# A change to a kernel

A Trainium2 kernel in Tile. Each change is traced through the code before it is run; then its result is given, and at the end why.

## The inputs

From the reference program:

~~~python
D_MODEL = 1024
BATCH = 1
SEQ = 256
DEPTH = 1
N_HEADS = 16
HEAD_DIM = D_MODEL // N_HEADS
D_FF = ((8 * D_MODEL // 3 + 255) // 256) * 256
CONV_WIDTH = 3
N_MIXERS = 2
MOBA_BLOCK = 256
MOBA_TOPK = 3
MOBA_QCHUNK = 32
SB_QBLOCK = 128
REL_BUCKETS = 32
REL_MAX_DIST = 128
NORM_EPS = 1e-6
NEG = -1e30
kernel_name = "moba_stickbreaking_convffn_hybrid"
_drawn_inputs = setup_inputs
def setup_inputs(seed: int = 0) -> dict:
    key = jax.random.key(seed)
    ks = jax.random.split(key, 12)
    D, F = D_MODEL, D_FF
    f32 = jnp.float32
    return {
        "x": jax.random.normal(ks[0], (BATCH, SEQ, D), f32),
        "attn_norm": 1.0 + 0.02 * jax.random.normal(ks[1], (DEPTH, D), f32),
        "w_qkv": jax.random.normal(ks[2], (DEPTH, D, 3 * D), f32) * D ** -0.5,
        "w_o": jax.random.normal(ks[3], (DEPTH, D, D), f32) * D ** -0.5,
        "rel_bias": 0.5 * jax.random.normal(ks[4], (N_HEADS, REL_BUCKETS), f32),
        "ffn_norm": 1.0 + 0.02 * jax.random.normal(ks[5], (DEPTH, D), f32),
        "w_up": jax.random.normal(ks[6], (DEPTH, D, 2 * F), f32) * D ** -0.5,
        "conv_w": jax.random.normal(ks[7], (DEPTH, CONV_WIDTH, 2 * F), f32) * CONV_WIDTH ** -0.5,
        "conv_b": 0.02 * jax.random.normal(ks[8], (DEPTH, 2 * F), f32),
        "w_down": jax.random.normal(ks[9], (DEPTH, F, D), f32) * F ** -0.5,
        "final_norm": 1.0 + 0.02 * jax.random.normal(ks[10], (D,), f32),
    }
def setup_inputs(seed=0):
    import zlib
    import numpy as np
    out = dict(_drawn_inputs(seed))
    spreads = {}
    factors = {'attn_norm': 7.05, 'ffn_norm': 3.673, 'conv_b': 3.938, 'final_norm': 2.917}
    for name, (base, spread) in spreads.items():
        noise = np.random.default_rng([zlib.crc32(name.encode()), seed]).standard_normal(out[name].shape)
        drawn = base * np.exp(spread * noise) if base else spread * noise
        out[name] = __import__('jax').numpy.asarray(drawn.astype(out[name].dtype))
    for name, factor in factors.items():
        out[name] = (out[name] * factor).astype(out[name].dtype)
    return out
~~~

## The kernel

This version passes the check below.

~~~python
import math
from contextlib import ExitStack
import concourse.bass as bass
import concourse.tile as tile
from concourse import mybir
from concourse._compat import with_exitstack
F32 = mybir.dt.float32
F32R = mybir.dt.float32r
BF16 = mybir.dt.bfloat16
AF = mybir.ActivationFunctionType
ALU = mybir.AluOpType
P = 128
S = 256
NT = S // P
D = 1024
KD = D // P
H = 16
HD = 64
NP = H // 2
F = 2816
NF = F // P
NG = NF // 2
BUCKETS = 32
MAX_DIST = 128
EPS = 1e-6
NEG = -1e30
LGT = 384
TAIL = 3
UNITS = 10
RAWS = 4
AHEAD = 6
WARM = 6
MORE_WARM = 2
def bucket_of(d):
    exact = BUCKETS // 2
    if d < exact:
        return d
    big = exact + int(math.log(d / exact) / math.log(MAX_DIST / exact) * (BUCKETS - exact))
    return min(big, BUCKETS - 1)
@with_exitstack
def tile_block(ctx: ExitStack, tc, x, attn_norm, w_qkv, w_o, rel_bias, ffn_norm, w_up, conv_w,
               conv_b, w_down, final_norm, out):
    nc = tc.nc
    ctx.enter_context(tc.manual_schedule())
    const = ctx.enter_context(tc.tile_pool(name="const", bufs=1))
    wraw = ctx.enter_context(tc.tile_pool(name="wraw", bufs=RAWS))
    wsp = ctx.enter_context(tc.tile_pool(name="wsp", bufs=UNITS))
    act = ctx.enter_context(tc.tile_pool(name="act", bufs=1))
    small = ctx.enter_context(tc.tile_pool(name="small", bufs=2))
    dram = ctx.enter_context(tc.tile_pool(name="dram", bufs=1, space=bass.MemoryType.DRAM))
    psA = ctx.enter_context(tc.tile_pool(name="psA", bufs=4, space=bass.MemoryType.PSUM))
    psW = ctx.enter_context(tc.tile_pool(name="psW", bufs=2, space=bass.MemoryType.PSUM))
    psT = ctx.enter_context(tc.tile_pool(name="psT", bufs=2, space=bass.MemoryType.PSUM))
    def acc():
        return psA.tile([P, 512], F32, name="acc")
    def bank():
        return psW.tile([P, 512], F32, name="bank")
    def spare():
        return psT.tile([P, 512], F32, name="spare")
    def mm(o, lhsT, rhs, start, stop):
        nc.tensor.matmul(o, lhsT, rhs, start=start, stop=stop, skip_group_check=True)
    wq, wo, wu, wd = w_qkv[0], w_o[0], w_up[0], w_down[0]
    raws = {}
    def load(key):
        kind, i = key
        t = wraw.tile([P, 2048], F32, name="raw")
        if kind in ("v", "o", "d"):
            src = {"v": wq[:, 2 * D:], "o": wo, "d": wd}[kind][2 * i * P:2 * (i + 1) * P, :]
            dst, src = t.rearrange("p (k c) -> p k c", k=2), src.rearrange("(k p) c -> p k c", p=P)
        else:
            w, base = {"qc": (wq, 0), "kc": (wq, D), "gc": (wu, 0), "uc": (wu, F)}[kind]
            src = w[:, base + 256 * i:base + 256 * (i + 1)].rearrange("(k p) c -> p k c", p=P)
            dst = t.rearrange("p (k c) -> p k c", k=KD)
        if key == ("v", 0):
            load_x(0, 2 * P)
            for r in range(2):
                nc.sync.dma_start(dst[:, r, :], src[:, r, :])
            load_x(2 * P, 2 * P)
        elif key == ("v", 1):
            nc.sync.dma_start(dst[:, 0, :], src[:, 0, :])
            load_x(4 * P, 4 * P)
            nc.sync.dma_start(dst[:, 1, :], src[:, 1, :])
        else:
            nc.sync.dma_start(dst, src)
        raws[key] = t
    def parts(g):
        kind, i = g
        if kind in ("v", "o", "d"):
            t = raws[kind, i].rearrange("p (k c) -> p k c", k=2)
            return [t[:, 0, :], t[:, 1, :]]
        pair = ("qc", "kc") if kind == "qk" else ("gc", "uc")
        j = i % 2
        return [raws[n, i // 2].rearrange("p (k c) -> p k c", k=KD)[:, :, j * P:(j + 1) * P] for n in pair]
    groups = [("v", i) for i in range(4)] + [("qk", p) for p in range(NP)] + [("o", i) for i in range(4)]
    first_tail = NG - TAIL
    for j in range(NF):
        groups.append(("up", j))
        if j >= 3 and j % 2 == 1 and (j - 3) // 2 < first_tail:
            groups.append(("d", (j - 3) // 2))
    groups += [("d", i) for i in range(first_tail, NG)]
    order = []
    for kind, i in groups:
        if kind in ("v", "o", "d"):
            order.append((kind, i))
        elif i % 2 == 0:
            order += [(n, i // 2) for n in (("qc", "kc") if kind == "qk" else ("gc", "uc"))]
    place = {g: n for n, g in enumerate(groups)}
    hi, lo = {}, {}
    state = {"hi": 0, "lo": 0, "load": 0, "by": nc.vector}
    def load_next():
        if state["load"] < len(order):
            load(order[state["load"]])
            state["load"] += 1
    def split_hi():
        n, u = divmod(state["hi"], 2)
        if n >= len(groups):
            return
        state["hi"] += 1
        g = groups[n]
        src = parts(g)[u]
        hi[g, u] = wsp.tile([P, 1024], F32R, name="whi", bufs=UNITS + 1)
        h = hi[g, u].rearrange("p (k c) -> p k c", k=KD) if len(src.shape) == 3 else hi[g, u]
        nc.scalar.activation(h, src, AF.Copy)
    def split_lo():
        n, u = divmod(state["lo"], 2)
        if state["lo"] == state["hi"]:
            return
        state["lo"] += 1
        g = groups[n]
        src = parts(g)[u]
        lo[g, u] = wsp.tile([P, 1024], F32R, name="wlo", bufs=UNITS)
        h, l = hi[g, u].bitcast(F32), lo[g, u]
        if len(src.shape) == 3:
            h, l = (a.rearrange("p (k c) -> p k c", k=KD) for a in (h, l))
        state["by"].tensor_tensor(l, src, h, op=ALU.subtract)
        if u if g[0] in ("v", "o", "d") else g[1] % 2:
            load_next()
    def unit(count=1):
        for _ in range(count):
            if state["hi"] == state["lo"]:
                split_hi()
            split_hi()
            split_lo()
    def split_to(g, ahead=0):
        n = 2 * (place[g] + 1) + ahead
        unit(max(0, n - state["lo"]))
    const.tile([P, 48], F32, name="gap")
    ident = const.tile([P, P], F32, name="ident")
    nc.gpsimd.memset(ident, 0.0)
    nc.gpsimd.affine_select(out=ident, in_=ident, compare_op=ALU.not_equal, fill=1.0, base=0,
                            pattern=[[-1, P]], channel_multiplier=1)
    xs = act.tile([P, NT, D], F32, name="xs")
    xt = [xs[:, t, :] for t in range(NT)]
    def load_x(b, n):
        c = slice(b, b + n)
        nc.sync.dma_start(xs[:, :, c], x[0, :, c].rearrange("(t p) c -> p t c", p=P))
    row1 = const.tile([KD, P], F32, name="row1")
    nc.scalar.dma_start(row1, attn_norm[0].rearrange("(k p) -> k p", p=P))
    load_next()
    for _ in range(RAWS - 1):
        load_next()
    rows = const.tile([P, 2, P], F32, name="rows")
    rb = const.tile([H, BUCKETS], F32, name="rb")
    ones = const.tile([P, P], F32, name="ones")
    nc.vector.memset(ones, 1.0)
    nc.vector.memset(rows[64:, :, :], 0.0)
    ROWS = {"w0": (0, 0), "w1": (0, 2 * NF), "g2": (0, 4 * NF), "w2": (1, 0), "b": (1, 2 * NF)}
    for name, src in (("g2", ffn_norm[0]), ("b", conv_b[0]), ("w0", conv_w[0, 0]), ("w1", conv_w[0, 1]),
                      ("w2", conv_w[0, 2])):
        i, r = ROWS[name]
        n = src.shape[0] // P
        nc.sync.dma_start(rows[r:r + n, i, :], src.rearrange("(k p) -> k p", p=P))
    nc.gpsimd.dma_start(rb, rel_bias)
    minus_half = const.tile([P, 1], F32, name="minus_half")
    nc.gpsimd.memset(minus_half, -0.5)
    params = const.tile([P, 2, P], F32, name="params")
    g2 = params[:, 0, 4 * NF:4 * NF + KD]
    g1 = const.tile([P, KD], F32, name="g1")
    def first_params():
        ps = bank()
        nc.tensor.transpose(ps[:, :KD], row1, ident[:KD, :KD])
        nc.scalar.activation(g1, ps[:, :KD], AF.Copy, scale=math.sqrt(D))
    def other_params():
        ps = spare()[:, :2 * P].rearrange("p (a b) -> p a b", a=2)
        for i in range(2):
            nc.tensor.transpose(ps[:, i, :], rows[:, i, :], ident)
        nc.scalar.activation(params, ps, AF.Copy)
        nc.scalar.activation(g2, g2, AF.Copy, scale=math.sqrt(D))
    act.tile([P, 48], F32, name="skew")
    yt = act.tile([P, 2, KD, S], F32R, name="yt")
    small.tile([P, 360], F32, name="gap", bufs=1)
    stat = small.tile([P, 2, NT], F32, name="stat", bufs=1)
    def rstds():
        r = small.tile([P, NT], F32, name="rstd")
        nc.vector.scalar_tensor_tensor(r, stat[:, 0, :], D * EPS, stat[:, 1, :], op0=ALU.add, op1=ALU.add)
        nc.gpsimd.tensor_tensor(r, r, minus_half.to_broadcast([P, NT]), op=ALU.pow)
        return r
    def spread(r, ps):
        for t in range(NT):
            nc.tensor.transpose(ps[:, t * P:(t + 1) * P], r[:, t:t + 1].to_broadcast([P, P]), ident)
        return ps[:, :S]
    def flipped_rows(k, ps=None):
        ps = (bank() if ps is None else ps).rearrange("p (a b) -> p a b", a=2)
        for a in range(2):
            for t in range(NT):
                nc.tensor.transpose(ps[:, a, t * P:(t + 1) * P], xt[t][:, (k + a) * P:(k + a + 1) * P], ident)
        return ps
    def columns_hi(ps, k, g, a):
        nc.scalar.activation(yt[:, 0, k + a, :], ps[:, a, :], AF.Copy, scale=g[:, k + a:k + a + 1])
    def columns_lo(ps, k, g, a):
        nc.vector.scalar_tensor_tensor(yt[:, 1, k + a, :], ps[:, a, :], g[:, k + a:k + a + 1],
                                       yt[:, 0, k + a, :].bitcast(F32), op0=ALU.mult, op1=ALU.subtract)
    def transposed(k, g, ps=None):
        ps = flipped_rows(k, ps)
        for part in (columns_hi, columns_lo):
            for a in range(2):
                part(ps, k, g, a)
    junk = [act.tile([P, D], BF16, name=f"junk{t}") for t in range(NT)]
    warm = spare()
    def keep_warm(n):
        for _ in range(n):
            mm(warm[:, :P], ones, ones, True, True)
    keep_warm(WARM)
    first_params()
    line = const.tile([H, LGT], F32, name="line")
    nc.gpsimd.memset(line[:, S:], NEG)
    d1 = S - 1
    while d1 >= 0:
        b = bucket_of(d1)
        d0 = d1
        while d0 > 0 and bucket_of(d0 - 1) == b:
            d0 -= 1
        n = d1 - d0 + 1
        nc.gpsimd.tensor_copy(line[:, S - 1 - d1:S - 1 - d1 + n], rb[:, b:b + 1].to_broadcast([H, n]))
        d1 = d0 - 1
    line_d = dram.tile([H, LGT], F32, name="line_d")
    nc.gpsimd.dma_start(line_d, line)
    att = ctx.enter_context(ExitStack())
    ap = att.enter_context(tc.tile_pool(name="ap", bufs=1))
    vs = ap.tile([P, NT, D], F32, name="vs")
    ot = ap.tile([P, 2, NP, S], F32R, name="ot")
    ap.tile([P, 48], F32, name="skew")
    rk, rq = (ap.tile([P, S], F32, name=n) for n in ("rk", "rq"))
    nc.vector.memset(stat[:, 1, :], 0.0)
    def rows_product(accs, lhs, g, kk, chains, start, stop, border=False):
        for t in range(NT):
            halves = [half for half in range(2) if (t, half) in chains]
            a_hi, a_lo = (lhs[:, i, t * P:(t + 1) * P] for i in range(2))
            for n, (a, w) in enumerate(((a_hi, hi), (a_lo, hi), (a_hi, lo))):
                for half in halves:
                    pieces = 2 if border and (t, n, half) == (NT - 1, 2, halves[-1]) else 1
                    size = 512 // pieces
                    for b in range(0, 512, size):
                        mm(accs[t, half][:, b:b + size], a, w[g, kk][:, half * 512 + b:half * 512 + b + size],
                           start and n == 0, (stop is True or stop == (t, half)) and n == 2)
    CHAINS = [(t, half) for t in range(NT) for half in range(2)]
    accs = {c: acc() for c in CHAINS}
    HALVES = [slice(0, 512), slice(512, D)]
    g = ("v", 0)
    for u in range(2):
        hi[g, u] = wsp.tile([P, 1024], F32R, name="whi", bufs=UNITS + 1)
        lo[g, u] = wsp.tile([P, 1024], F32R, name="wlo", bufs=UNITS)
    state["hi"] = state["lo"] = 2
    def half_hi(u, half, copy):
        c = HALVES[half]
        copy(hi[g, u][:, c], parts(g)[u][:, c])
    def half_lo(u, half):
        c = HALVES[half]
        nc.vector.tensor_tensor(lo[g, u][:, c], parts(g)[u][:, c], hi[g, u][:, c].bitcast(F32), op=ALU.subtract)
    def first_products(half, w, n):
        for t in range(NT):
            mm(accs[t, half], yt[:, n, 0, t * P:(t + 1) * P], w[g, 0][:, HALVES[half]], w is hi and n == 0, False)
    ps = flipped_rows(0)
    keep_warm(MORE_WARM)
    half_hi(0, 0, nc.vector.tensor_copy)
    columns_hi(ps, 0, g1, 0)
    half_hi(0, 1, nc.scalar.copy)
    columns_lo(ps, 0, g1, 0)
    columns_hi(ps, 0, g1, 1)
    half_lo(0, 0)
    columns_lo(ps, 0, g1, 1)
    half_lo(0, 1)
    half_hi(1, 0, nc.scalar.copy)
    half_hi(1, 1, nc.vector.tensor_copy)
    for half in range(2):
        half_lo(1, half)
    for half in range(2):
        for n in range(2):
            first_products(half, hi, n)
    for half in range(2):
        first_products(half, lo, 0)
    load_next()
    for i in range(4):
        if i < 3:
            transposed(2 * i + 2, g1)
        if i == 2:
            other_params()
        for kk in range(2):
            k = 2 * i + kk
            if k:
                rows_product(accs, yt[:, :, k, :], ("v", i), kk, CHAINS, False, k == KD - 1)
        if i:
            unit(2)
        else:
            for _ in range(2):
                split_hi()
                split_lo()
        if i == 1:
            nc.scalar.activation(junk[0], xt[0], AF.Square, accum_out=stat[:, 0, 0:1])
        if i == 2:
            nc.scalar.activation(junk[1], xt[1], AF.Square, accum_out=stat[:, 0, 1:2])
            r1 = rstds()
    ps = spread(r1, bank())
    for t, half in CHAINS:
        c = slice(half * 512, (half + 1) * 512)
        if half == 0:
            nc.scalar.activation(vs[:, t, c], accs[t, half], AF.Copy, scale=r1[:, t:t + 1])
        else:
            nc.vector.tensor_scalar(vs[:, t, c], accs[t, half], r1[:, t:t + 1], None, op0=ALU.mult)
    nc.vector.tensor_copy(rk, ps)
    nc.vector.tensor_scalar(rq, rk, HD ** -0.5, None, op0=ALU.mult)
    unit(2)
    def backwards(a):
        (step, n), _ = a.ap
        return bass.AP(tensor=a.tensor, offset=a.offset + P - 1, ap=[[step, n], [P, NT], [-1, P]])
    qt, kt, sc, pt, bias, sums, turned = {}, {}, {}, {}, {}, {}, {}
    STEPS = [(0, 1), (2, 3, 4), (5, 6, 7)]
    OPENING = [step[0] for step in STEPS]
    TILES = ((slice(0, P), slice(P, S)), (slice(P, 3 * P), slice(0, S)))
    def load_bias(p):
        bias[p] = ap.tile([P, 2, S], F32, name="bias", bufs=3)
        src = bass.AP(tensor=line_d.tensor, offset=line_d.offset + 2 * p * LGT,
                      ap=[[1, P], [LGT, 2], [1, S]])
        nc.gpsimd.dma_start(bias[p], src)
    def project(p, which):
        g = ("qk", p)
        o = (spare if p in OPENING else acc)()[:, :S]
        for k in range(KD):
            w_hi, w_lo = (w[g, which][:, k * P:(k + 1) * P] for w in (hi, lo))
            mm(o, w_hi, yt[:, 0, k, :], k == 0, False)
            mm(o, w_hi, yt[:, 1, k, :], False, False)
            mm(o, w_lo, yt[:, 0, k, :], False, k == KD - 1)
        t = ap.tile([P, S], F32, name="qt" if which == 0 else "kt", bufs=3)
        if which == 0:
            nc.vector.tensor_tensor(t.rearrange("p (t q) -> p t q", t=NT), backwards(o), backwards(rq), op=ALU.mult)
            qt[p] = t
        else:
            nc.vector.tensor_tensor(t, o, rk, op=ALU.mult)
            kt[p] = t
    def weights():
        return ap.tile([P, 768], F32, name="weights", bufs=6)
    def scores(p):
        sc[p] = weights().rearrange("p (a c) -> p a c", a=2)
        m = small.tile([P, 4], F32, name="mx")
        pss = [(bank if p in OPENING else acc)() for _ in range(2)]
        for t in range(NT):
            for a, ps in enumerate(pss):
                r = slice(a * HD, (a + 1) * HD)
                mm(ps[:, t * P:(2 * t + 1) * P], qt[p][r, t * P:(t + 1) * P], kt[p][r, :(t + 1) * P], True, True)
        for a, ps in enumerate(pss):
            for t, (c, b) in enumerate(TILES):
                nc.vector.tensor_tensor_reduce(
                    out=sc[p][:, a, c], in0=ps[:, c], in1=bias[p][:, a, b], op0=ALU.add, op1=ALU.max,
                    scale=1.0, scalar=-3.0e38, accum_out=m[:, 2 * a + t:2 * a + t + 1])
        nz = small.tile([P, 8], F32, name="nz", bufs=4)
        nm, z = nz[:, :4], nz[:, 4:]
        sums[p] = z
        nc.vector.tensor_scalar(nm, m, -1.0, None, op0=ALU.mult)
        for a in range(2):
            for t, (c, _) in enumerate(TILES):
                j = slice(2 * a + t, 2 * a + t + 1)
                nc.scalar.activation(sc[p][:, a, c], sc[p][:, a, c], AF.Exp, bias=nm[:, j], accum_out=z[:, j])
    def turn(p, rz, queue=nc.sync):
        rz = rz.rearrange("p (a t) -> p a t", a=2)
        nc.vector.reciprocal(rz, sums[p].rearrange("p (a t) -> p a t", a=2))
        for t, (c, _) in enumerate(TILES):
            w = sc[p][:, :, c]
            nc.vector.tensor_tensor(w, w, rz[:, :, t:t + 1].to_broadcast([P, 2, c.stop - c.start]), op=ALU.mult)
        blocks = weights()
        nc.vector.transpose(blocks.rearrange("p (J g i) -> p g J i", J=4, g=6),
                            sc[p].rearrange("p a (c J i) -> p (a c) J i", c=3, J=4))
        turned[p] = dram.tile([P, 768], F32, name=f"turned{p}")
        for i in range(4):
            c = slice(i * 192, (i + 1) * 192)
            queue.dma_start(turned[p][:, c].rearrange("(J j) c -> j J c", J=4),
                            blocks[i * 32:(i + 1) * 32, :].rearrange("j (J c) -> j J c", J=4))
    def fetch(p):
        t = weights()
        nc.sync.dma_start(t, turned[p])
        t = t.rearrange("p (I g i) -> p g I i", I=4, g=6)
        pt[p] = [(t[:, 3 * a:3 * a + 2], t[:, 3 * a + 2]) for a in range(2)]
    def normalise(p):
        rz = small.tile([P, 4], F32, name="rz")
        nc.vector.reciprocal(rz, sums[p])
        for a in range(2):
            for t, (c, _) in enumerate(TILES):
                j = slice(2 * a + t, 2 * a + t + 1)
                nc.vector.tensor_scalar(sc[p][:, a, c], sc[p][:, a, c], rz[:, j], None, op0=ALU.mult)
    def flip(p):
        t = weights().rearrange("p (a c) -> p a c", a=2)
        for a in range(2):
            ps = spare()[:, :384]
            for c in range(3):
                c = slice(c * P, (c + 1) * P)
                nc.tensor.transpose(ps[:, c], sc[p][:, a, c], ident)
            nc.scalar.activation(t[:, a, :], ps, AF.Copy)
        pt[p] = [(t[:, a, :S], t[:, a, S:]) for a in range(2)]
    def mix(p):
        ps = (bank if p in OPENING else spare)()[:, :S]
        for i, q in ((0, slice(0, S)), (1, slice(P, S))):
            for a in range(2):
                r = slice(a * HD, (a + 1) * HD)
                v = vs[:, i, p * P + a * HD:p * P + (a + 1) * HD]
                mm(ps[r, q], v, pt[p][a][i], i == 0, i == 1)
        h, l = (ot[:, n, p, :].rearrange("p (t q) -> p t q", t=NT) for n in range(2))
        nc.scalar.activation(h, backwards(ps), AF.Copy)
        nc.vector.tensor_tensor(l, backwards(ps), h.bitcast(F32), op=ALU.subtract)
    for p in STEPS[0]:
        load_bias(p)
    last = ()
    for step in STEPS:
        if last:
            rz = bank()
            for p in step:
                load_bias(p)
        for j, p in enumerate(last):
            turn(p, rz[:, 4 * j:4 * j + 4])
            if j:
                fetch(last[j - 1])
        if last:
            fetch(last[-1])
        for j, p in enumerate(step):
            split_to(("qk", p))
            for which in range(2):
                state["by"] = nc.gpsimd if last and 2 * j + which < 3 else nc.vector
                project(p, which)
                if not (step == STEPS[1] and (j, which) == (2, 1)):
                    unit(2 if not last and which == 0 else 1)
        for p in last:
            mix(p)
        last = step[1:] + step[:1]
        for p in last:
            scores(p)
    accs = {}
    EARLY, LATE = list(range(STEPS[-1][0])), list(STEPS[-1])
    def o_part(t, half, ks):
        if (t, half) not in accs:
            accs[t, half] = acc()
        for k in ks:
            split_to(("o", k // 2))
            rows_product(accs, ot[:, :, k, :], ("o", k // 2), k % 2, [(t, half)], k == 0, k == LATE[-1],
                         (t, half, k) == (1, 1, LATE[-1]))
    state["by"] = nc.vector
    rz = bank()
    turn(last[0], rz[:, :4])
    turn(last[1], rz[:, 4:8], nc.scalar)
    fetch(last[0])
    normalise(last[2])
    fetch(last[1])
    unit(3)
    for t, half in CHAINS[:3]:
        o_part(t, half, EARLY)
    o_part(1, 1, EARLY[:-2])
    flip(last[2])
    o_part(1, 1, EARLY[-2:])
    split_to(("o", 3))
    for p in LATE:
        mix(p)
    split_to(("up", 0))
    for k in LATE[:-1]:
        for t in range(NT):
            o_part(t, 0, [k])
    split_to(("up", 1))
    nc.scalar.activation(junk[0][:, :1], ones[:, :1], AF.Silu)
    def residual(t, half):
        c = slice(half * 512, (half + 1) * 512)
        nc.vector.tensor_tensor(xt[t][:, c], xt[t][:, c], accs[t, half], op=ALU.add)
    def squares(t, half):
        c = slice(half * 512, (half + 1) * 512)
        nc.scalar.activation(junk[t][:, c], xt[t][:, c], AF.Square, accum_out=stat[:, half, t:t + 1])
    for t in range(NT):
        o_part(t, 0, LATE[-1:])
        residual(t, 0)
    o_part(0, 1, LATE)
    residual(0, 1)
    o_part(1, 1, LATE[:1])
    for k in (0, 2):
        transposed(k, g2, ps=acc())
    for t in range(NT):
        squares(t, 0)
    squares(0, 1)
    o_part(1, 1, LATE[1:])
    residual(1, 1)
    att.close()
    fp = ctx.enter_context(tc.tile_pool(name="fp", bufs=1))
    gf = fp.tile([P, D], F32, name="gf")
    nc.gpsimd.dma_start(gf, bass.AP(tensor=final_norm.tensor, offset=final_norm.offset, ap=[[0, P], [1, D]]))
    at = {}
    accs = {}
    rb2 = fp.tile([P, S], F32, name="rb2")
    def taps(col):
        return tuple(params[:, i, r + col:r + col + 1] for i, r in (ROWS[n] for n in ("w0", "w1", "w2", "b")))
    def up_ps():
        return bank().rearrange("p (a s) -> p a s", a=2)
    def up_k(j, ps, ks):
        for a in range(2):
            for k in ks:
                w_hi, w_lo = (w[("up", j), a][:, k * P:(k + 1) * P] for w in (hi, lo))
                mm(ps[:, a, :], w_hi, yt[:, 0, k, :], k == 0 and a == 0, False)
                mm(ps[:, a, :], w_hi, yt[:, 1, k, :], False, False)
                mm(ps[:, a, :], w_lo, yt[:, 0, k, :], False, k == KD - 1)
    def up(j):
        split_to(("up", j))
        ps = up_ps()
        up_k(j, ps, range(KD))
        gates(j, ps)
    cv, sl = {}, {}
    def gates(j, ps):
        if j < NF:
            u = fp.tile([P, 2, S], F32, name="u", bufs=2)
            nc.vector.tensor_tensor(u, ps, rb2.unsqueeze(1).to_broadcast([P, 2, S]), op=ALU.mult)
            c = cv[j] = fp.tile([P, 2, S], F32, name="cv", bufs=2)
            for a in range(2):
                w0, w1, w2, b = taps(a * NF + j)
                nc.scalar.activation(c[:, a, :], u[:, a, :], AF.Identity, scale=w2, bias=b)
        if j > 0:
            s = sl[j - 1]
            nc.vector.tensor_tensor(s, s, cv[j - 1][:, 1, :], op=ALU.mult)
            at[j - 1] = fp.tile([P, 2, S], F32R, name="at", bufs=10)
            nc.scalar.activation(at[j - 1][:, 0, :], s, AF.Copy)
        unit()
        if j < NF:
            for a in range(2):
                w0, w1, w2, b = taps(a * NF + j)
                nc.vector.scalar_tensor_tensor(c[:, a, 1:], u[:, a, :S - 1], w1, c[:, a, 1:],
                                               op0=ALU.mult, op1=ALU.add)
                nc.vector.scalar_tensor_tensor(c[:, a, 2:], u[:, a, :S - 2], w0, c[:, a, 2:],
                                               op0=ALU.mult, op1=ALU.add)
        if j > 0:
            nc.vector.tensor_tensor(at[j - 1][:, 1, :], s, at[j - 1][:, 0, :].bitcast(F32), op=ALU.subtract)
        unit()
        if j < NF:
            sl[j] = fp.tile([P, S], F32, name="sl", bufs=2)
            nc.scalar.activation(sl[j], c[:, 0, :], AF.Silu)
    def down(i, chains, whole=False):
        split_to(("d", i))
        for c in chains:
            if c not in accs:
                accs[c] = acc()
        for kk in range(2):
            k = 2 * i + kk
            rows_product(accs, at[k], ("d", i), kk, chains, k == 0,
                         k == NF - 1 or (CHAINS[3] if whole and kk else False), kk == 1 and chains == CHAINS)
    first = [up_ps() for _ in range(2)]
    up_k(0, first[0], range(0, 4))
    for k in (4, 6):
        transposed(k, g2, ps=acc())
    squares(1, 1)
    up_k(1, first[1], range(0, 4))
    up_k(0, first[0], range(4, 8))
    ps = spread(rstds(), acc())
    unit(2)
    nc.vector.tensor_copy(rb2, ps)
    up_k(1, first[1], range(4, 8))
    for j in range(NF):
        if j < 2:
            gates(j, first[j])
        else:
            up(j)
        if j == 4:
            nc.scalar.activation(gf, gf, AF.Copy, scale=math.sqrt(D))
        split_to(("up", j), AHEAD if j < 8 else AHEAD + 2)
        i = (j - 3) // 2
        if j >= 3 and j % 2 == 1 and i < first_tail:
            down(i, CHAINS, i == first_tail - 1)
            split_to(("d", i), AHEAD if j < 8 else AHEAD + 2)
    gates(NF, None)
    xg = [fp.tile([P, D], F32, name=f"xg{t}") for t in range(NT)]
    ends = {t: fp.tile([P, 4], F32, name=f"ends{t}") for t in range(NT)}
    def weighted(t, c, y):
        nc.vector.tensor_tensor(xg[t][:, c], y, gf[:, c], op=ALU.mult)
    def square(t, c, n, y):
        nc.scalar.activation(junk[t][:, c], y, AF.Square, accum_out=ends[t][:, n:n + 1])
    def add_part(t, c, part):
        y = xt[t][:, c]
        nc.vector.tensor_tensor(y, y, part, op=ALU.add)
        return y
    def finish(t, n):
        square(t, LAST[t], n, last[t])
        r = small.tile([P, 1], F32, name="rf")
        nc.vector.scalar_tensor_tensor(r, ends[t][:, n:n + 1], D * EPS, ends[t][:, 3:4], op0=ALU.add, op1=ALU.add)
        nc.gpsimd.tensor_tensor(r, r, minus_half, op=ALU.pow)
        weighted(t, LAST[t], last[t])
        o = fp.tile([P, D], F32, name="o", bufs=2)
        rows = out[0, t * P:(t + 1) * P, :]
        for c in QUARTERS:
            nc.vector.tensor_scalar(o[:, c], xg[t][:, c], r, None, op0=ALU.mult)
            nc.sync.dma_start(rows[:, c], o[:, c])
        nc.scalar.activation(o[:, :512], xg[t][:, :512], AF.Copy, scale=r)
        nc.scalar.dma_start(rows[:, :512], o[:, :512])
    QUARTERS = [slice(512, 768), slice(768, D)]
    LAST = [slice(512, D), QUARTERS[1]]
    last = {}
    parts_1 = [bank()[:, :256] for _ in QUARTERS]
    for c, part in zip(QUARTERS, parts_1):
        nc.vector.tensor_tensor(part, xt[1][:, c], accs[1, 1][:, c.start - 512:c.stop - 512], op=ALU.add)
    for i in range(first_tail, NG - 1):
        down(i, CHAINS[:2])
    left, right = slice(0, 512), slice(512, D)
    down(NG - 1, [(0, 0)])
    y = add_part(0, left, accs[0, 0])
    square(0, left, 3, y)
    weighted(0, left, y)
    down(NG - 1, [(0, 1)])
    last[0] = add_part(0, right, accs[0, 1])
    finish(0, 0)
    for i in range(first_tail, NG):
        down(i, [(1, 0)])
    y = add_part(1, left, accs[1, 0])
    square(1, left, 2, y)
    weighted(1, left, y)
    for c, part in zip(QUARTERS, parts_1):
        for i in range(first_tail, NG):
            for kk in range(2):
                a_hi, a_lo = (at[2 * i + kk][:, n, P:] for n in range(2))
                for n, (a, w) in enumerate(((a_hi, hi), (a_lo, hi), (a_hi, lo))):
                    mm(part, a, w[("d", i), kk][:, c], False, n == 2 and i == NG - 1 and kk == 1)
        if c == LAST[1]:
            last[1] = part
        else:
            square(1, c, 0, part)
            weighted(1, c, part)
            nc.vector.tensor_tensor(ends[1][:, 3:4], ends[1][:, 2:3], ends[1][:, 0:1], op=ALU.add)
    finish(1, 1)
_INS = ["x", "attn_norm", "w_qkv", "w_o", "rel_bias", "ffn_norm", "w_up", "conv_w", "conv_b", "w_down",
        "final_norm"]
_OUTS = [((1, S, D), "float32")]
def kernel(**inputs):
    import numpy as _np
    import concourse.bacc as _bacc
    import concourse.tile as _tile
    from concourse import mybir as _mybir
    from concourse.bass_utils import run_bass_kernel_spmd as _run
    nc = _bacc.Bacc("TRN2", target_bir_lowering=False, num_devices=1)
    arrays, args = {}, []
    for name in _INS:
        a = _np.ascontiguousarray(inputs[name])
        arrays[f"in_{name}_dram"] = a
        args.append(nc.dram_tensor(f"in_{name}_dram", a.shape, _mybir.dt.from_np(a.dtype), kind="ExternalInput").ap())
    for i, (shape, dtype) in enumerate(_OUTS):
        dt = _mybir.dt.from_np(_np.dtype(dtype))
        args.append(nc.dram_tensor(f"out_{i}_dram", shape, dt, kind="ExternalOutput").ap())
    with _tile.TileContext(nc) as tc:
        tile_block(tc, *args)
    r = _run(nc, [arrays], core_ids=[0])
    return r.results[0]["out_0_dram"]
~~~

## The check

Each version is built for the chip and then run in the instruction-level simulator with its race detector on. The run must end, and the outputs must be finite and agree with the reference within bounds. A version can fail by a data race, a semaphore race, a deadlock, NaN or inf, wrong values, a read of memory that it has not written, or a refusal by the build. The simulator fills memory that was never written with NaN and refuses most reads of bytes that still belong to an earlier tile. Tile gives a tile its slot at its first write; tiles of one tag take their slots in the order in which the code first writes them, while other ready work may be reordered; a deadlock over slots is found when the kernel is built.

## Change 1, to the kernel above

~~~diff
--- before.py
+++ after.py
@@ -106,7 +106,7 @@
             order += [(n, i // 2) for n in (("qc", "kc") if kind == "qk" else ("gc", "uc"))]
     place = {g: n for n, g in enumerate(groups)}
     hi, lo = {}, {}
-    state = {"hi": 0, "lo": 0, "load": 0, "by": nc.vector}
+    state = {"hi": 0, "lo": 0, "load": 0, "by": nc.vector, "room": None}
     def load_next():
         if state["load"] < len(order):
             load(order[state["load"]])
@@ -134,7 +134,10 @@
             h, l = (a.rearrange("p (k c) -> p k c", k=KD) for a in (h, l))
         state["by"].tensor_tensor(l, src, h, op=ALU.subtract)
         if u if g[0] in ("v", "o", "d") else g[1] % 2:
-            load_next()
+            if state["room"] is True:
+                state["room"] = wraw.tile([P, 2048], F32, name="raw")
+            else:
+                load_next()
     def unit(count=1):
         for _ in range(count):
             if state["hi"] == state["lo"]:
@@ -188,11 +191,14 @@
         nc.scalar.activation(g2, g2, AF.Copy, scale=math.sqrt(D))
     act.tile([P, 48], F32, name="skew")
     yt = act.tile([P, 2, KD, S], F32R, name="yt")
-    small.tile([P, 360], F32, name="gap", bufs=1)
+    small.tile([P, 104], F32, name="gap", bufs=1)
     stat = small.tile([P, 2, NT], F32, name="stat", bufs=1)
+    total = small.tile([P, S], F32, name="total", bufs=1)
     def rstds():
         r = small.tile([P, NT], F32, name="rstd")
         nc.vector.scalar_tensor_tensor(r, stat[:, 0, :], D * EPS, stat[:, 1, :], op0=ALU.add, op1=ALU.add)
+        return power(r)
+    def power(r):
         nc.gpsimd.tensor_tensor(r, r, minus_half.to_broadcast([P, NT]), op=ALU.pow)
         return r
     def spread(r, ps):
@@ -238,8 +244,8 @@
     att = ctx.enter_context(ExitStack())
     ap = att.enter_context(tc.tile_pool(name="ap", bufs=1))
     vs = ap.tile([P, NT, D], F32, name="vs")
+    ap.tile([P, 48], F32, name="skew")
     ot = ap.tile([P, 2, NP, S], F32R, name="ot")
-    ap.tile([P, 48], F32, name="skew")
     rk, rq = (ap.tile([P, S], F32, name=n) for n in ("rk", "rq"))
     nc.vector.memset(stat[:, 1, :], 0.0)
     def rows_product(accs, lhs, g, kk, chains, start, stop, border=False):
@@ -324,6 +330,24 @@
         (step, n), _ = a.ap
         return bass.AP(tensor=a.tensor, offset=a.offset + P - 1, ap=[[step, n], [P, NT], [-1, P]])
     qt, kt, sc, pt, bias, sums, turned = {}, {}, {}, {}, {}, {}, {}
+    def swap(stage, memory):
+        for i in range(4):
+            c = slice(i * 512, (i + 1) * 512)
+            nc.gpsimd.dma_start(memory[:, c].rearrange("(J j) c -> j J c", J=4),
+                                stage[i * 32:(i + 1) * 32, :].rearrange("j (J c) -> j J c", J=4))
+        nc.gpsimd.dma_start(xs.rearrange("p t c -> p (t c)"), memory)
+        load_next()
+    def to_columns():
+        stage = state["room"]
+        to = stage.rearrange("p (b n t j) -> p t b n j", b=4, n=KD, t=NT)
+        for t in range(NT):
+            nc.vector.transpose(to[:, t], xt[t].rearrange("p (n b i) -> p b n i", b=4, n=KD))
+        swap(stage, dram.tile([P, 2048], F32, name="by_columns"))
+    by_columns = xs.rearrange("p t c -> p (t c)").rearrange("p (c n t j) -> p n t c j", c=4, n=KD, t=NT)
+    by_rows = xs.rearrange("p t c -> p (t c)").rearrange("p (b t n i) -> p t n b i", b=4, t=NT, n=KD)
+    def to_rows(part):
+        to = state["room"].rearrange("p (c t n i) -> p t c n i", c=4, n=KD, t=NT)
+        nc.vector.transpose(to[:, part], by_columns[:, :, part].rearrange("p n c j -> p c n j"))
     STEPS = [(0, 1), (2, 3, 4), (5, 6, 7)]
     OPENING = [step[0] for step in STEPS]
     TILES = ((slice(0, P), slice(P, S)), (slice(P, 3 * P), slice(0, S)))
@@ -434,6 +458,10 @@
             for which in range(2):
                 state["by"] = nc.gpsimd if last and 2 * j + which < 3 else nc.vector
                 project(p, which)
+                if step == STEPS[1] and (j, which) == (0, 0):
+                    state["room"] = True
+                if step == STEPS[1] and (j, which) == (1, 0):
+                    to_columns()
                 if not (step == STEPS[1] and (j, which) == (2, 1)):
                     unit(2 if not last and which == 0 else 1)
         for p in last:
@@ -441,15 +469,17 @@
         last = step[1:] + step[:1]
         for p in last:
             scores(p)
-    accs = {}
     EARLY, LATE = list(range(STEPS[-1][0])), list(STEPS[-1])
-    def o_part(t, half, ks):
-        if (t, half) not in accs:
-            accs[t, half] = acc()
+    columns = [acc().rearrange("p (a s) -> p a s", a=2) for _ in range(KD // 2)]
+    def o_part(ns, ks):
         for k in ks:
             split_to(("o", k // 2))
-            rows_product(accs, ot[:, :, k, :], ("o", k // 2), k % 2, [(t, half)], k == 0, k == LATE[-1],
-                         (t, half, k) == (1, 1, LATE[-1]))
+            w_hi, w_lo = (w[("o", k // 2), k % 2] for w in (hi, lo))
+            for n in ns:
+                o, c = columns[n // 2][:, n % 2, :], slice(n * P, (n + 1) * P)
+                mm(o, w_hi[:, c], ot[:, 0, k, :], k == 0 and n % 2 == 0, False)
+                mm(o, w_hi[:, c], ot[:, 1, k, :], False, False)
+                mm(o, w_lo[:, c], ot[:, 0, k, :], False, k == LATE[-1])
     state["by"] = nc.vector
     rz = bank()
     turn(last[0], rz[:, :4])
@@ -458,39 +488,35 @@
     normalise(last[2])
     fetch(last[1])
     unit(3)
-    for t, half in CHAINS[:3]:
-        o_part(t, half, EARLY)
-    o_part(1, 1, EARLY[:-2])
+    for m in range(3):
+        o_part((2 * m, 2 * m + 1), EARLY)
+    o_part((6, 7), EARLY[:-2])
     flip(last[2])
-    o_part(1, 1, EARLY[-2:])
+    o_part((6, 7), EARLY[-2:])
     split_to(("o", 3))
     for p in LATE:
         mix(p)
     split_to(("up", 0))
     for k in LATE[:-1]:
-        for t in range(NT):
-            o_part(t, 0, [k])
+        o_part(range(4), [k])
     split_to(("up", 1))
     nc.scalar.activation(junk[0][:, :1], ones[:, :1], AF.Silu)
-    def residual(t, half):
-        c = slice(half * 512, (half + 1) * 512)
-        nc.vector.tensor_tensor(xt[t][:, c], xt[t][:, c], accs[t, half], op=ALU.add)
-    def squares(t, half):
-        c = slice(half * 512, (half + 1) * 512)
-        nc.scalar.activation(junk[t][:, c], xt[t][:, c], AF.Square, accum_out=stat[:, half, t:t + 1])
-    for t in range(NT):
-        o_part(t, 0, LATE[-1:])
-        residual(t, 0)
-    o_part(0, 1, LATE)
-    residual(0, 1)
-    o_part(1, 1, LATE[:1])
-    for k in (0, 2):
-        transposed(k, g2, ps=acc())
-    for t in range(NT):
-        squares(t, 0)
-    squares(0, 1)
-    o_part(1, 1, LATE[1:])
-    residual(1, 1)
+    squares = [t.bitcast(F32)[:, :S] for t in junk]
+    def added(n):
+        h = by_columns[:, n]
+        o, y_hi, y_lo, sq = (a.rearrange("p (t c j) -> p t c j", t=NT, c=4) for a in
+                             (columns[n // 2][:, n % 2, :], yt[:, 0, n, :], yt[:, 1, n, :], squares[n % 2]))
+        nc.vector.tensor_tensor(h, h, o, op=ALU.add)
+        nc.scalar.activation(y_hi, h, AF.Copy, scale=g2[:, n:n + 1])
+        for t in range(NT):
+            nc.vector.scalar_tensor_tensor(y_lo[:, t], h[:, t], g2[:, n:n + 1], y_hi[:, t].bitcast(F32),
+                                           op0=ALU.mult, op1=ALU.subtract)
+        nc.scalar.activation(sq, h, AF.Square)
+        if n:
+            nc.gpsimd.tensor_tensor(total, squares[0] if n == 1 else total, squares[n % 2], op=ALU.add)
+    for n in range(KD):
+        o_part([n], LATE[-1:] if n < 4 else LATE)
+        added(n)
     att.close()
     fp = ctx.enter_context(tc.tile_pool(name="fp", bufs=1))
     gf = fp.tile([P, D], F32, name="gf")
@@ -552,14 +578,16 @@
             rows_product(accs, at[k], ("d", i), kk, chains, k == 0,
                          k == NF - 1 or (CHAINS[3] if whole and kk else False), kk == 1 and chains == CHAINS)
     first = [up_ps() for _ in range(2)]
-    up_k(0, first[0], range(0, 4))
-    for k in (4, 6):
-        transposed(k, g2, ps=acc())
-    squares(1, 1)
+    up_k(0, first[0], range(KD))
+    ps = acc()
+    for t in range(NT):
+        mm(ps[:, t:t + 1], total[:, t * P:(t + 1) * P], ones[:, :1], True, True)
+    r2 = small.tile([P, NT], F32, name="rstd")
+    nc.vector.tensor_scalar(r2, ps[:, :NT], D * EPS, None, op0=ALU.add)
+    power(r2)
     up_k(1, first[1], range(0, 4))
-    up_k(0, first[0], range(4, 8))
-    ps = spread(rstds(), acc())
     unit(2)
+    ps = spread(r2, acc())
     nc.vector.tensor_copy(rb2, ps)
     up_k(1, first[1], range(4, 8))
     for j in range(NF):
@@ -569,6 +597,12 @@
             up(j)
         if j == 4:
             nc.scalar.activation(gf, gf, AF.Copy, scale=math.sqrt(D))
+        if j == 7:
+            state["room"] = True
+        if j in (8, 10):
+            to_rows((j - 8) // 2)
+        if j == 10:
+            swap(state["room"], dram.tile([P, 2048], F32, name="by_rows"))
         split_to(("up", j), AHEAD if j < 8 else AHEAD + 2)
         i = (j - 3) // 2
         if j >= 3 and j % 2 == 1 and i < first_tail:
@@ -577,13 +611,17 @@
     gates(NF, None)
     xg = [fp.tile([P, D], F32, name=f"xg{t}") for t in range(NT)]
     ends = {t: fp.tile([P, 4], F32, name=f"ends{t}") for t in range(NT)}
+    def row(t, c):
+        return by_rows[:, t, c.start // P:c.stop // P]
+    def like_rows(a):
+        return a.rearrange("p (n b i) -> p n b i", b=4, i=32) if len(a.shape) == 2 else a
     def weighted(t, c, y):
-        nc.vector.tensor_tensor(xg[t][:, c], y, gf[:, c], op=ALU.mult)
+        nc.vector.tensor_tensor(like_rows(xg[t][:, c]), like_rows(y), like_rows(gf[:, c]), op=ALU.mult)
     def square(t, c, n, y):
-        nc.scalar.activation(junk[t][:, c], y, AF.Square, accum_out=ends[t][:, n:n + 1])
+        nc.scalar.activation(like_rows(junk[t][:, c]), like_rows(y), AF.Square, accum_out=ends[t][:, n:n + 1])
     def add_part(t, c, part):
-        y = xt[t][:, c]
-        nc.vector.tensor_tensor(y, y, part, op=ALU.add)
+        y = row(t, c)
+        nc.vector.tensor_tensor(y, y, like_rows(part), op=ALU.add)
         return y
     def finish(t, n):
         square(t, LAST[t], n, last[t])
@@ -603,7 +641,8 @@
     last = {}
     parts_1 = [bank()[:, :256] for _ in QUARTERS]
     for c, part in zip(QUARTERS, parts_1):
-        nc.vector.tensor_tensor(part, xt[1][:, c], accs[1, 1][:, c.start - 512:c.stop - 512], op=ALU.add)
+        nc.vector.tensor_tensor(like_rows(part), row(1, c),
+                                like_rows(accs[1, 1][:, c.start - 512:c.stop - 512]), op=ALU.add)
     for i in range(first_tail, NG - 1):
         down(i, CHAINS[:2])
     left, right = slice(0, 512), slice(512, D)
~~~

### Trace

1. The diff in order:
 - `state["room"]` is added; in `split_lo` one `load_next()` is replaced by a `raw` tile (tag `raw`, 4 slots).
 - In `small`, `gap` shrinks 360 to 104 and `total` [P, 256] arrives. `power` is split from `rstds`.
 - `skew` moves before `ot` in `ap`.
 - `swap`, `to_columns`, `to_rows` and the views `by_columns`, `by_rows` of `xs` are new, with two DRAM tiles.
 - The step loop sets `room` and calls `to_columns`.
 - `o_part` now computes transposed products in four `acc` banks, two groups per bank. `added` replaces residual, squares and transposes.
 - The second norm sums squares by matmul with `ones`.
 - At j = 7, 8 and 10 `room` is used again.
 - The tail reads `row(t, c)`, and operands pass through `like_rows`.

2. Space. 104 + 256 = 360 floats, so `small` does not grow. `skew` only swaps places. `room` uses an existing tag. SBUF totals stay the same.

3. Is `state["room"]` a tile when `to_columns` runs, rather than `True`? Counting `lo`: 2 preset, 4 after i = 0, then 6, 8, 10, then 12 after the lone `unit(2)`. STEPS[0] adds 2+1+2+1, giving 18. In STEPS[1], after `project(2, 0)`, `room` becomes True and `unit(1)` runs index 18: divmod gives n = 9, u = 0, group ("qk", 5). 5 % 2 is 1, so the branch is taken and `room` is a tile. Index 19 (u = 1) calls `load_next()`, which is o0. Then `project(3, 0)` and `to_columns`. The name is good.

4. Do the raw slots hold? After index 19 the live raws are qc3, kc3, o0 and `room`, which makes four. o0 is written first in code, `room` second; qc2 and kc2 have both been read by then. `swap` ends with `load_next()` (o1), which takes a slot once room's four reading DMAs have finished; those are earlier in the code. Index 22 loads o2 and 23 loads o3. The first o1 split is index 26, after its load. Every wait points backwards in code, so no cycle arises.

5. Second use. `lo` is 18+5 = 23 after STEPS[1], 29 after STEPS[2], 32 after `unit(3)`, 34 and 36 after up0 and up1, 38 after `unit(2)`. Then gates and AHEAD give 40 (j=0), 42, 44, 46 then 48 with d0, 50, 52 then 54 with d1, 56 (j=6), 58 at j = 7. `room` becomes True; `split_to(("up", 7), 6)` asks 58, nothing. After `down(2)` the target is 60: indices 58 and 59 are ("d", 3), and u = 1 triggers the tile. At j = 8 the gates run 60 and 61 (up10, no trigger), then `to_rows(0)` has a tile. Live raws there: gc5, uc5, d4, `room`. Indices 62 and 63 load gc6 and uc6, 65 loads d5, 68 and 69 load gc7 and uc7; `swap` then loads d6. Splits need gc6 at hi 66 and d5 at hi 70 (issued with lo 69), both loaded earlier. No KeyError and never a fifth live tile.

6. Is the layout right? `to_columns` writes, per 32×32 block, stage[32c+i, (b n t j)] = x[t, token 32c+j, feature 128n+32b+i]. `swap` with block i=c copies stage rows 32c.., column chunk J=b, into memory[32b+i, 512c + (n t j)]. `by_columns` reads (c n t j), so partition p of n is feature 128n+p, matching g2 and the product's output rows. `to_rows(part)` writes room[32b+j, (c t n i)]; swap gives memory[32c+j, 512b + (t n i)], and `by_rows` reads (b t n i) as t, n, b, i. For c = 512:768, `row` takes n = 4:6, [P,2,4,32]; `like_rows` of a 256 column slice gives the same shape. Values agree.

7. Could `xs` be overwritten early, or read late? Its previous readers (PE transposes, both Square activations, the DVE transposes) precede the DMA in code and belong to the tracked tile. The DMA reading `memory` follows four writes on the gpsimd queue; the Trainium skill's DMA page says a queue does not order them, yet both are accesses of one tracked DRAM tile, so Tile waits on the completion semaphores. The same holds for the second swap before `parts_1`.

8. PSUM bits. Bank m holds n = 2m in columns 0:256 and 2m+1 in 256:512. The only start is k = 0, n even, issued before any odd-group product, since the even n stands first in `ns`. The skill's PSUM page says a start clears the entire bank's bits and that a later matmul without it overwrites where clear; so the odd group's first product overwrites and the rest add. For n = 6, 7: k = 0..2, then 3, 4, then LATE 5, 6, 7. For n < 4: 5, 6 then 7. For n = 4, 5: EARLY then LATE. Each k occurs once.

9. Does `added(0)` collide with PE writing n = 1 in that bank? Tile serialises two engines in one bank of one tensor, so the product waits for the read. Closed.

10. Product direction. lhsT `w_hi[:, c]` is [K=128, 128 output features], rhs `ot[:, 0, k, :]` is [K, 256 tokens]; the output is features by tokens, token order t, c, j. The three hi/lo terms are kept.

11. Split weight life. o uses indices 24..31; up1's lo, 34 and 35, needs the slots of 24 and 25 (k = 0, 1), last read in `o_part((6, 7), EARLY[:-2])`, earlier in code. hi 36 with 11 slots needs 25. No cycle.

12. The norm. n = 0 writes `squares[0]`, n = 1 writes `squares[1]` and `total` starts as their sum, so no unwritten read. n = 2..7 add on. `squares` are 1024 bytes of 2048-byte junk rows, tracked. GpSimd reads only SBUF, on its own partitions. `ps[:, t]` gets the sum over 128 partitions; the second start clears bits, not data. r2 = (sum + D·EPS)^-0.5, with sqrt(D) in g2, as needed.

13. Operand forms. `tensor_tensor` takes h as three free dims; the skill names three 3-D patterns for it. `scalar_tensor_tensor` is cut over t to two. Both DVE SBUF inputs start at partition 0; only o is in PSUM. `ps = acc()` reuses columns[0], whose last reader was `added(1)`.

14. Forecast. No fault follows from the lines. The riskiest new access is the `raw` slot borrowed by `room`; the skipped load and the `load_next()` closing `swap` keep four live. What remains is a builder limit on the multi-dimensional activations or on the widening bitcast of `junk`. A pass is expected.

Verdict before the run: it passes the check (chance of passing: 84 in 100).

### Result

The version passed the check.

## Why change 1 passed

A near version deadlocked:

~~~text
DeadlockException: Deadlock detected!
Tile raw_705 (needed by I-707, InstStreamTranspose from kernel.py::342) is waiting for a slot of tag 'raw' (without tag= or offset=, a tile's tag is its name) of pool 'wraw' (bufs=4); all of that tag's slots are held by raw_475, raw_508, raw_643, raw_676.
If the tiles on a line above must be live at the same time, raise bufs= for their tag or give some of them another tag.
  line 688, in kernel: with _tile.TileContext(nc) as tc:
~~~

From that version to this one:

~~~diff
--- before.py
+++ after.py
@@ -107,5 +107,5 @@
     place = {g: n for n, g in enumerate(groups)}
     hi, lo = {}, {}
-    state = {"hi": 0, "lo": 0, "load": 0, "by": nc.vector}
+    state = {"hi": 0, "lo": 0, "load": 0, "by": nc.vector, "room": None}
     def load_next():
         if state["load"] < len(order):
@@ -135,5 +135,8 @@
         state["by"].tensor_tensor(l, src, h, op=ALU.subtract)
         if u if g[0] in ("v", "o", "d") else g[1] % 2:
-            load_next()
+            if state["room"] is True:
+                state["room"] = wraw.tile([P, 2048], F32, name="raw")
+            else:
+                load_next()
     def unit(count=1):
         for _ in range(count):
@@ -328,6 +331,4 @@
         return bass.AP(tensor=a.tensor, offset=a.offset + P - 1, ap=[[step, n], [P, NT], [-1, P]])
     qt, kt, sc, pt, bias, sums, turned = {}, {}, {}, {}, {}, {}, {}
-    def stream(name):
-        return wraw.tile([P, 2048], F32, name="raw"), dram.tile([P, 2048], F32, name=name)
     def swap(stage, memory):
         for i in range(4):
@@ -336,14 +337,15 @@
                                 stage[i * 32:(i + 1) * 32, :].rearrange("j (J c) -> j J c", J=4))
         nc.gpsimd.dma_start(xs.rearrange("p t c -> p (t c)"), memory)
+        load_next()
     def to_columns():
-        stage, memory = stream("by_columns")
+        stage = state["room"]
         to = stage.rearrange("p (b n t j) -> p t b n j", b=4, n=KD, t=NT)
         for t in range(NT):
             nc.vector.transpose(to[:, t], xt[t].rearrange("p (n b i) -> p b n i", b=4, n=KD))
-        swap(stage, memory)
+        swap(stage, dram.tile([P, 2048], F32, name="by_columns"))
     by_columns = xs.rearrange("p t c -> p (t c)").rearrange("p (c n t j) -> p n t c j", c=4, n=KD, t=NT)
     by_rows = xs.rearrange("p t c -> p (t c)").rearrange("p (b t n i) -> p t n b i", b=4, t=NT, n=KD)
-    def to_rows(part, stage):
-        to = stage.rearrange("p (c t n i) -> p t c n i", c=4, n=KD, t=NT)
+    def to_rows(part):
+        to = state["room"].rearrange("p (c t n i) -> p t c n i", c=4, n=KD, t=NT)
         nc.vector.transpose(to[:, part], by_columns[:, :, part].rearrange("p n c j -> p c n j"))
     STEPS = [(0, 1), (2, 3, 4), (5, 6, 7)]
@@ -457,4 +459,6 @@
                 state["by"] = nc.gpsimd if last and 2 * j + which < 3 else nc.vector
                 project(p, which)
+                if step == STEPS[1] and (j, which) == (0, 0):
+                    state["room"] = True
                 if step == STEPS[1] and (j, which) == (1, 0):
                     to_columns()
@@ -594,10 +598,10 @@
         if j == 4:
             nc.scalar.activation(gf, gf, AF.Copy, scale=math.sqrt(D))
-        if j == 8:
-            stage, memory = stream("by_rows")
+        if j == 7:
+            state["room"] = True
         if j in (8, 10):
-            to_rows((j - 8) // 2, stage)
+            to_rows((j - 8) // 2)
         if j == 10:
-            swap(stage, memory)
+            swap(state["room"], dram.tile([P, 2048], F32, name="by_rows"))
         split_to(("up", j), AHEAD if j < 8 else AHEAD + 2)
         i = (j - 3) // 2
~~~

The tightest place is tag `raw`, with four slots. In the near version `to_columns` called `stream`, asking for a `raw` tile on top of the load stream. Indices 14 and 15 had loaded qc3 and kc3, and indices 18 and 19 loaded o0 and o1; these are likely raw_475, raw_508, raw_643 and raw_676, since the message gives only ids. The waiter is I-707, an InstStreamTranspose writing raw_705. qc3 and kc3 are freed only by splits 22 and 23, and o0 and o1 by later ones, all issued behind that transpose. Tile's deadlock check stopped the build.

In the passing version `state["room"] = True` stands just before the `unit` that runs index 18, and `if state["room"] is True:` makes that trigger take the tile instead of a load. Index 19 loads o0, so qc3, kc3, o0 and `room` fill the four slots exactly. The `load_next()` at the end of `swap` brings o1, whose slot is freed by DMAs earlier in the code. The second use does the same: index 59 takes the tile in place of gc6, leaving gc5, uc5, d4 and `room`. The build stopped at the first use, so the message does not show whether the near version's `stream("by_rows")` at j = 8 would deadlock too. The deciding rule joins the message, by which all slots of the tag are held, to the code, in which every holder's release lies behind the waiter.

On a chip. No chip run of this version is shown, and a pass in the simulator leaves that open.

The trace in hindsight. The forecast was right. Steps 3, 4 and 5 decided it, by running `lo` to 18 and 58 and counting four live `raw` tiles at each use. Recounted: index 18 is ("qk", 5), u = 0; index 59 is ("d", 3), u = 1; index 35 reuses the `wlo` slot of 25. The pass settles step 14's doubt about the activations and the `junk` bitcast for this build and simulator. Steps 7 and 9 rested on Tile's tracking of the DRAM tile and the PSUM bank, where the race detector reported nothing.

To carry over. When a change borrows a slot from a tag that a prefetch stream keeps full, count the live tiles at the borrower's first write, and check that a load was skipped early enough that not every slot is held by a tile released only behind the borrower.
